# A change to a kernel

A Trainium2 kernel in Tile. Each change is traced through the code before it is run; then its result is given, and at the end why.

## The inputs

From the reference program:

~~~python
D_MODEL = 1024
BATCH = 1
SEQ = 1024
DEPTH = 1
CHUNK = 64
HEAD_DIM = 64
CONV_GROUPS = 8
CONV_DIM = CONV_GROUPS * HEAD_DIM
RWKV_HEADS = 8
RWKV_DIM = RWKV_HEADS * HEAD_DIM
MIX_DIM = CONV_DIM + RWKV_DIM
CONV_K = 3
DECAY_RANK = 64
ICLR_RANK = 64
GATE_RANK = 160
D_FF = 2816
RWKV_COLS = 3 * RWKV_DIM + DECAY_RANK + ICLR_RANK + GATE_RANK
IN_COLS = 3 * CONV_DIM + RWKV_COLS
RMS_EPS = 1e-6
GN_EPS = HEAD_DIM * 1e-5
PLE_DIM = 256
SWA_HEADS = 8
SWA_KV_HEADS = 2
SWA_GROUP = SWA_HEADS // SWA_KV_HEADS
WINDOW = 128
SWA_BLOCK = WINDOW
FOX_HEADS = 8
FOX_BLOCK = 128
D_FF_2 = 4 * D_MODEL
N_BRANCH = 2
SWA_Q = SWA_HEADS * HEAD_DIM
SWA_KV = SWA_KV_HEADS * HEAD_DIM
FOX_W = FOX_HEADS * HEAD_DIM
GATE_W = N_BRANCH * D_MODEL
SPLIT_POINTS = tuple(np.cumsum([SWA_Q, SWA_KV, SWA_KV, FOX_W, FOX_W, FOX_W, FOX_HEADS]).tolist())
D_IN = SPLIT_POINTS[-1] + GATE_W
_drawn_inputs = setup_inputs
def setup_inputs(seed=0):
    out = dict(first_inputs(seed))
    for name, value in second_inputs(seed + 1).items():
        if name != "x":
            out[name + "_2"] = value
    return out
def setup_inputs(seed=0):
    import zlib
    import numpy as np
    out = dict(_drawn_inputs(seed))
    spreads = {}
    factors = {'w2': 3.13,
     'a0': 3.302,
     'k_k': 5.714,
     'k_a': 5.447,
     'lnx_w': 5.952,
     'lnx_b': 8.0,
     'post_mix_g': 3.338,
     'pre_ffn_g': 3.315,
     'ffn_conv_b': 5.706,
     'post_ffn_g': 4.714,
     'g_mix_2': 8.0,
     'swa_sinks_2': 8.0,
     'g_mlp_2': 4.219,
     'g_ple_2': 8.0,
     'g_final_2': 2.878}
    for name, (base, spread) in spreads.items():
        noise = np.random.default_rng([zlib.crc32(name.encode()), seed]).standard_normal(out[name].shape)
        drawn = base * np.exp(spread * noise) if base else spread * noise
        out[name] = __import__('jax').numpy.asarray(drawn.astype(out[name].dtype))
    for name, factor in factors.items():
        out[name] = (out[name] * factor).astype(out[name].dtype)
    return out
~~~

## The kernel

This version passes the check below. Parts that the changes do not touch are left out, as marked.

~~~python
import math
from contextlib import ExitStack
import numpy as np
import concourse.bass as bass
import concourse.tile as tile
from concourse import mybir
from concourse.masks import make_identity
from concourse._compat import with_exitstack
F32 = mybir.dt.float32
F32R = mybir.dt.float32r
AF = mybir.ActivationFunctionType
ALU = mybir.AluOpType
AX = mybir.AxisListType
PSUM = bass.MemoryType.PSUM
D = 1024
NB = 8
H = 512
DC = math.exp(-0.5)
NEG = -1.0e30
CH1 = (5, 5, 4, 4, 4)
CH2 = (5, 5, 5, 5, 4, 4, 4)
BUFS = dict(am=2, q=10, t=32, nt=5, tp=14, tg=4, tr=1, mt=1, pr=1, nm=1, hst=1, xs=2, hw=2, wc=4, cd=2, sm=10, m4=4, edge=12)
PBUFS = dict(mm=3, sp=2, sc=2, sy=1)
class VecMap:
    def __init__(self, table):
        self.n, self.at = 0, {}
        for name, cols in table:
            self.at[name] = self.n
            self.n += cols
VM = VecMap((
    ("pre_mix_g", 8), ("conv_a_w", 12), ("shift_mu", 15), ("w0", 4), ("a0", 4), ("k_k", 4), ("k_a", 4),
    ("r_k", 4), ("lnx_w", 4), ("lnx_b", 4), ("post_mix_g", 8), ("pre_ffn_g", 8), ("ffn_conv_w", 132),
    ("ffn_conv_b", 44), ("post_ffn_g", 8), ("g_mix_2", 8), ("b_forget_2", 1), ("g_mlp_2", 8),
    ("g_ple_2", 8), ("g_final_2", 8),
))
class Tiles:
    def __init__(self, pool, bufs):
        self.pool, self.bufs = pool, bufs
    def __call__(self, tag, shape, dt=F32, name=None):
        return self.pool.tile(shape, dt, tag=tag, name=name or tag, bufs=self.bufs[tag])
class Kernel:
    def __init__(self, ctx, tc, vec):
        nc = self.nc = tc.nc
        e = ctx.enter_context
        c = self.const = e(tc.tile_pool(name="const", bufs=1))
        self.wp = e(tc.tile_pool(name="wp", bufs=2))
        self.tiny_pool = e(tc.tile_pool(name="tiny", bufs=2))
        self.a = Tiles(e(tc.tile_pool(name="act", bufs=1)), BUFS)
        self.p = Tiles(e(tc.tile_pool(name="psum", bufs=1, space=PSUM)), PBUFS)
        self.dp = e(tc.tile_pool(name="dram", bufs=1, space=bass.MemoryType.DRAM))
        self.vec = c.tile([128, VM.n], F32, name="vec")
        nc.sync.dma_start(out=self.vec, in_=vec)
        self.ident = c.tile([128, 128], F32, name="ident")
        make_identity(nc, self.ident)
        self.ones = c.tile([128, 128], F32R, name="ones_r")
        nc.vector.tensor_scalar(out=self.ones, in0=self.ident, scalar1=0.0, scalar2=1.0, op0=ALU.mult, op1=ALU.add)
    def t(self, name, dt=F32, tag="nt"):
        return self.a(tag, [128, H], dt, name)
    def q(self, name, dt=F32, shape=(128, 1024)):
        return self.a("q", list(shape), dt, name)
    def ps(self, tag, shape=(128, H), name=None):
        return self.p(tag, list(shape), F32, name or "ps_" + tag)
    def pair(self, tag="t", name="pr"):
        if tag == "q":
            x = self.q(name + "q", F32R, (128, 2, H))
            return x[:, 0], x[:, 1]
        return self.t(name + "h", F32R, tag), self.t(name + "l", F32R, tag)
    def dram(self, name, blocks):
        return self.dp.tile([blocks, 128, 1024], F32, name=name)
    def vc(self, name, i):
        c = VM.at[name] + i
        return self.vec[:, c:c + 1]
    def load(self, src, hf, name="ld", tag="nt"):
        x = self.t(name, tag=tag)
        self.nc.sync.dma_start(out=x, in_=src[:, hs(hf)])
        return x
    def split(self, src, pair):
        self.nc.scalar.copy(out=pair[0], in_=src)
        self.nc.vector.tensor_tensor(out=pair[1], in0=src, in1=pair[0], op=ALU.subtract)
    def load_w(self, wd, m, kb=8, cols=128):
        nc = self.nc
        raw = self.wp.tile([128, kb, cols], F32, tag="wr", name="wr")
        hi = self.wp.tile([128, kb, cols], F32R, tag="wh", name="wh")
        lo = self.wp.tile([128, kb, cols], F32R, tag="wl", name="wl")
        nc.sync.dma_start(out=raw, in_=wd[m])
        nc.scalar.copy(out=hi, in_=raw)
        nc.vector.tensor_tensor(out=lo, in0=raw, in1=hi, op=ALU.subtract)
        return hi, lo
    def mm3(self, w, x, hf, kb, cols=128, c0=0, n=H):
        ps = self.ps("mm")[:cols, :n]
        for j in range(kb):
            xh, xl = x[j][hf]
            for i, (a, b) in enumerate(((w[0], xh), (w[0], xl), (w[1], xh))):
                self.nc.tensor.matmul(
                    ps, lhsT=a[:, j, :cols], rhs=b[:, c0:c0 + n],
                    start=j == 0 and i == 0, stop=j == kb - 1 and i == 2)
        return ps
    def dense(self, wd, m, x, kb=8, halves=(0, 1), cols=128):
        w = self.load_w(wd, m, kb, cols)
        for hf in halves:
            yield hf, self.mm3(w, x, hf, kb, cols)
    def newton_rsqrt(self, v, q, th):
        nc = self.nc
        s, y, u = [self.tiny_pool.tile([128, 16], F32, tag=f"{th}{i}", name=f"tiny{i}")[:, :q] for i in range(1, 4)]
        nc.scalar.activation(out=s, in_=v, func=AF.Sqrt)
        nc.vector.reciprocal(y, s)
        nc.vector.tensor_tensor(out=u, in0=y, in1=y, op=ALU.mult)
        nc.vector.tensor_tensor(out=u, in0=u, in1=v, op=ALU.mult)
        nc.vector.tensor_scalar(out=u, in0=u, scalar1=-0.5, scalar2=1.5, op0=ALU.mult, op1=ALU.add)
        nc.vector.tensor_tensor(out=y, in0=y, in1=u, op=ALU.mult)
        return y
    def bcast_rsqrt(self, src, scale, add, op1=ALU.add, tag="nt"):
        nc = self.nc
        n = src.shape[-1]
        q = n // 32
        r = self.t("rs", tag=tag)[:, :n]
        nc.vector.transpose(out=r, in_=src)
        v = self.tiny_pool.tile([128, 16], F32, tag=tag + "0", name="tiny0")[:, :q]
        nc.vector.tensor_scalar(
            out=v, in0=r.rearrange("p (a b) -> p a b", b=32)[:, :, 0:1].rearrange("p a b -> p (a b)"),
            scalar1=scale, scalar2=add, op0=ALU.mult, op1=op1)
        y = self.newton_rsqrt(v, q, tag)
        nc.vector.transpose(
            out=r.rearrange("p (a b) -> p a b", b=32),
            in_=y.rearrange("p (a b) -> p a b", b=1).to_broadcast([128, q, 32]))
        return r
    def part_sum(self, x, lhs, tag="nt", ptag="sp"):
        n = x.shape[-1]
        pr = self.t("smh", F32R, tag)[:, :n], self.t("sml", F32R, tag)[:, :n]
        self.split(x, pr)
        ps = self.ps(ptag)[:, :n]
        self.nc.tensor.matmul(ps, lhsT=lhs, rhs=pr[0], start=True, stop=False)
        self.nc.tensor.matmul(ps, lhsT=lhs, rhs=pr[1], start=False, stop=True)
        return ps
    def rstd(self, srcs):
        nc = self.nc
        n = srcs[0].shape[-1]
        acc = None
        for s in srcs:
            sq = self.t("sq")[:, :n]
            nc.scalar.activation(out=sq, in_=s, func=AF.Square)
            if acc is not None:
                nc.vector.tensor_tensor(out=sq, in0=acc, in1=sq, op=ALU.add)
            acc = sq
        return self.bcast_rsqrt(self.part_sum(acc, self.ones), 1.0 / D, 1e-6)
    def norm_to(self, src, gname):
        nc = self.nc
        r = self.rstd(src)
        out = []
        for j in range(NB):
            x = self.t("xn")
            nc.vector.scalar_tensor_tensor(
                out=x, in0=src[j], scalar=self.vc(gname, j), in1=r, op0=ALU.mult, op1=ALU.mult)
            pr = self.pair(name="x")
            self.split(x, pr)
            out.append(pr)
        return out
    def norm_add(self, src, gname, res_d, hf):
        nc = self.nc
        r = self.rstd(src)
        for j in range(NB):
            x = self.load(res_d[j], hf, "res")
            nc.vector.scalar_tensor_tensor(
                out=src[j], in0=src[j], scalar=self.vc(gname, j), in1=r, op0=ALU.mult, op1=ALU.mult)
            nc.vector.tensor_tensor(out=src[j], in0=src[j], in1=x, op=ALU.add)
    def spill(self, src, dst, hf):
        for j in range(NB):
            self.nc.scalar.dma_start(out=dst[j][:, hs(hf)], in_=src[j])
    def load_pairs(self, srcs, hf, name="y", tag="t", tmp="nt"):
        out = []
        for s in srcs:
            x = self.load(s, hf, tag=tmp)
            pr = self.pair(tag, name)
            self.split(x, pr)
            out.append(pr)
        return out
def hs(hf):
    return slice(H * hf, H * hf + H)
def halves(x0, x1):
    return [list(p) for p in zip(x0, x1)]
def one(x, hf):
    return [{hf: p} for p in x]
class Mixer:
    def __init__(self, k, a, ya_d, yb_d):
        self.k, self.w, self.ya_d, self.yb_d = k, a, ya_d, yb_d
        nc = k.nc
        c = k.const
        self.d = {n: k.dram("d_" + n, 4) for n in ("sig", "aa", "g", "k", "r", "v")}
        self.d_l = k.dp.tile([8, 2, 16, 32, 32], F32, name="d_l")
        self.d_m = k.dp.tile([8, 2, 16, 8, 4, 32], F32, name="d_m")
        self.d_n = k.dp.tile([8, 4, 32, 32, 8], F32, name="d_n")
        self.hst = {}
        self.omu = c.tile([128, 15], F32, name="omu")
        self.oka = c.tile([128, 4], F32, name="oka")
        for t, n, name in ((self.omu, 15, "shift_mu"), (self.oka, 4, "k_a")):
            v = k.vec[:, VM.at[name]:VM.at[name] + n]
            nc.vector.tensor_scalar(out=t, in0=v, scalar1=-1.0, scalar2=1.0, op0=ALU.mult, op1=ALU.add)
        bo = k.t("bo")[:, 0:128]
        nc.vector.memset(bo, 0.0)
        nc.vector.memset(bo[0:64, 0:64], 1.0)
        nc.vector.memset(bo[64:128, 64:128], 1.0)
        self.bone = c.tile([128, 128], F32R, name="bone")
        nc.vector.tensor_copy(self.bone, bo)
        self.cmask = c.tile([128, H], F32, name="cmask")
        nc.vector.memset(self.cmask, 1.0)
        nc.vector.memset(self.cmask[:, 0:449:64], 0.0)
        self.amask = c.tile([128, 128], F32, name="amask")
        nc.gpsimd.memset(self.amask, 1.0)
        for p in (0, 64):
            for c0, base in ((0, -1), (64, 0)):
                blk = self.amask[p:p + 64, c0:c0 + 64]
                nc.gpsimd.affine_select(
                    out=blk, in_=blk, pattern=[[1, 64]], compare_op=ALU.is_ge, fill=0.0, base=base,
                    channel_multiplier=-1)
    def mix(self, blocks, mc, rows=128, tag="nt"):
        k = self.k
        nc = k.nc
        prev = None
        mu = k.vc("shift_mu", mc)[:rows]
        for hf, ps in blocks:
            o = k.t("mix", tag=tag)
            nc.scalar.activation(out=o[:rows], in_=ps, func=AF.Copy, scale=self.omu[:rows, mc:mc + 1])
            nc.vector.scalar_tensor_tensor(
                out=o[:rows, 1:], in0=ps[:, :-1], scalar=mu, in1=o[:rows, 1:], op0=ALU.mult, op1=ALU.add)
            if prev is not None:
                nc.vector.scalar_tensor_tensor(
                    out=o[:rows, 0:1], in0=prev, scalar=mu, in1=o[:rows, 0:1], op0=ALU.mult, op1=ALU.add)
            else:
                prev = k.a("m4", [128, 1], name="edge")[:rows]
                nc.scalar.copy(out=prev, in_=ps[:, H - 1:H])
            yield hf, o
    def low_rank(self, j, hf, name, terms, func, bias=None):
        k = self.k
        nc = k.nc
        ps = k.ps("mm", name="psl")
        for i, (w, x) in enumerate(terms):
            nc.tensor.matmul(ps, lhsT=w[:, 128 * j:128 * j + 128], rhs=x, start=i == 0, stop=i == len(terms) - 1)
        o = k.t("lo")
        if bias is not None:
            nc.scalar.activation(out=o, in_=ps, func=func, bias=k.vc(bias, j))
        else:
            nc.scalar.copy(out=o, in_=ps)
        nc.scalar.dma_start(out=self.d[name][j][:, hs(hf)], in_=o)
    def decay_rate(self, xn):
        k = self.k
        nc = k.nc
        w = k.t("wa_w", tag="tp")
        nc.sync.dma_start(out=w, in_=self.w["w2a2"])
        for hf, x in self.mix(k.dense(self.w["w_in1"], 24, xn), 12):
            nc.scalar.activation(out=x[0:64], in_=x[0:64], func=AF.Tanh)
            for j in range(4):
                self.low_rank(j, hf, "sig", [(w[0:64], x[0:64])], AF.Sigmoid, "w0")
                self.low_rank(j, hf, "aa", [(w[64:128], x[64:128])], AF.Sigmoid, "a0")
    def gate(self, xn):
        k = self.k
        nc = k.nc
        w = [k.t(n, tag="tg") for n in ("g2a_w", "g2b_w")]
        nc.sync.dma_start(out=w[0], in_=self.w["g2a"])
        nc.sync.dma_start(out=w[1][:32], in_=self.w["g2b"])
        g0 = {}
        for hf, x in self.mix(k.dense(self.w["w_in1"], 25, xn), 13, tag="tg"):
            nc.scalar.activation(out=x, in_=x, func=AF.Sigmoid)
            g0[hf] = x
        for hf, x in self.mix(k.dense(self.w["w_in1t"], 0, xn, cols=32), 14, rows=32):
            nc.scalar.activation(out=x[:32], in_=x[:32], func=AF.Sigmoid)
            for j in range(4):
                self.low_rank(j, hf, "g", [(w[0], g0[hf]), (w[1][:32], x[:32])], None)
    def krv(self, j, xn):
        for n, b in (("k", 1), ("r", 0), ("v", 2)):
            for hf, t in self.mix(self.k.dense(self.w["w_in1"], 12 + 4 * b + j, xn), 4 * b + j):
                self.k.nc.scalar.dma_start(out=self.d[n][j][:, hs(hf)], in_=t)
    def conv(self, j, xn):
# ... lines 273 to 276 left out
        for hf, ps in k.dense(w, j, xn):
            nc.scalar.copy(out=z[hf], in_=ps)
        for hf, ps in k.dense(w, 8 + j, xn):
            nc.vector.tensor_tensor(out=z[hf], in0=z[hf], in1=ps, op=ALU.mult)
            nc.scalar.activation(out=o[hf], in_=z[hf], func=AF.Copy, scale=cw(2))
            for i in (1, 2):
                nc.vector.scalar_tensor_tensor(
# ... lines 284 to 288 left out
        for hf, ps in k.dense(w, 4 + j, xn):
            nc.vector.tensor_tensor(out=o[hf], in0=o[hf], in1=ps, op=ALU.mult)
            nc.scalar.dma_start(out=self.ya_d[j][:, hs(hf)], in_=o[hf])
    def pre(self, u):
        k = self.k
        nc = k.nc
        j, hf = u
        d = self.d
        ch = lambda ap: ap.rearrange("p (c t) -> p c t", t=64)
        sig = k.load(d["sig"][j], hf, "sig", "tp")
        kt = k.load(d["k"][j], hf, "kt", "tp")
        aa = k.load(d["aa"][j], hf, "aa", "tp")
        rt = k.load(d["r"][j], hf, "rt", "tp")
        vt = k.load(d["v"][j], hf, "vt", "tp")
        cum = k.t("cum", tag="tp")
        nc.vector.tensor_tensor_scan(
            out=cum, data0=self.cmask, data1=sig, initial=0.0, op0=ALU.mult, op1=ALU.add)
        W, Wi = k.t("W", tag="tp"), k.t("Wi", tag="tp")
        nc.scalar.activation(out=W, in_=cum, func=AF.Exp, scale=-DC)
        nc.scalar.activation(out=Wi, in_=cum, func=AF.Exp, scale=DC)
        wc = k.a("wc", [128, 8])
        nc.scalar.copy(out=wc, in_=W[:, 63:512:64])
        sq = k.t("sq", tag="tp")
        nc.scalar.activation(out=sq, in_=kt, func=AF.Square, scale=k.vc("k_k", j))
        rn = k.bcast_rsqrt(k.part_sum(sq, self.bone, tag="tp"), 1.0, 1e-24, op1=ALU.max, tag="tp")
        kk = k.t("kk", tag="tp")
        nc.vector.scalar_tensor_tensor(out=kk, in0=kt, scalar=k.vc("k_k", j), in1=rn, op0=ALU.mult, op1=ALU.mult)
        ar = k.q("ar", shape=(128, 8, 2, 64))
        bk = k.q("bk", shape=(128, 8, 2, 64))
        nc.vector.scalar_tensor_tensor(
            out=ar[:, :, 0, 1:], in0=ch(kk)[:, :, 1:], scalar=-1.0, in1=ch(W)[:, :, :-1], op0=ALU.mult, op1=ALU.mult)
        nc.vector.tensor_scalar(
            out=ar[:, :, 0, 0:1], in0=ch(kk)[:, :, 0:1], scalar1=-1.0, scalar2=None, op0=ALU.mult)
        nc.vector.tensor_tensor(out=ar[:, :, 1, :], in0=ch(rt), in1=ch(W), op=ALU.mult)
        nc.vector.tensor_tensor(out=kk, in0=kk, in1=aa, op=ALU.mult)
        nc.vector.tensor_tensor(out=bk[:, :, 0, :], in0=ch(kk), in1=ch(Wi), op=ALU.mult)
        nc.scalar.activation(out=aa, in_=aa, func=AF.Identity, scale=k.vc("k_a", j), bias=self.oka[:, j:j + 1])
        nc.vector.tensor_tensor(out=aa, in0=aa, in1=kt, op=ALU.mult)
        nc.vector.tensor_tensor(out=bk[:, :, 1, :], in0=ch(aa), in1=ch(Wi), op=ALU.mult)
        nc.vector.scalar_tensor_tensor(
            out=aa, in0=rt, scalar=k.vc("r_k", j), in1=aa, op0=ALU.mult, op1=ALU.mult)
        bv = k.t("bv", tag="tp")
        nc.vector.tensor_tensor(out=bv, in0=k.part_sum(aa, self.bone, tag="tp"), in1=vt, op=ALU.mult)
        return u, ar, bk, vt, wc, bv
    def solve(self, st):
        k = self.k
        nc = k.nc
        (j, hf), ar, bk, vt, wc, bv = st
        ui = 2 * j + hf
        am = k.a("am", [128, 8, 2, 128], name="am")
        for g in range(2):
            for p in range(2):
                q = slice(64 * p, 64 * p + 64)
                ps = k.ps("sp", (128, 4, 128), "psA")
                for i in range(4):
                    nc.tensor.matmul(
                        ps[:, i, :], lhsT=bk[q, 4 * g + i].rearrange("p a t -> p (a t)"),
                        rhs=ar[q, 4 * g + i].rearrange("p a t -> p (a t)"), start=True, stop=True)
                nc.vector.tensor_tensor(
                    out=am[:, 4 * g:4 * g + 4, p], in0=ps,
                    in1=self.amask.rearrange("p (a t) -> p a t", a=1).to_broadcast([128, 4, 128]), op=ALU.mult)
        amu = am.rearrange("p c h t -> p (c h) t")
        d_l, d_m, d_n = self.d_l[ui], self.d_m[ui], self.d_n[ui]
        for b in range(2):
            nc.sync.dma_start(out=d_l[b].rearrange("u i t -> i u t"), in_=amu[32 * b:32 * b + 32, :, 32 * b:32 * b + 32])
        lt = k.q("lt", shape=(128, 32, 32))
        for r in range(4):
            nc.sync.dma_start(out=lt[32 * r:32 * r + 32], in_=d_l.rearrange("b u i t -> (b u) i t"))
        bt = k.q("bt", shape=(128, 8, 128))
        uv = k.q("uv", shape=(128, 8, 128))
        nc.gpsimd.memset(uv[0:64], 0.0)
        for g in range(2):
            ps = k.ps("sp", (128, 4, 128), "psB")
            for i in range(4):
                nc.tensor.transpose(ps[:, i], bk[:, 4 * g + i].rearrange("p a t -> p (a t)"), k.ident)
            nc.scalar.copy(out=bt[:, 4 * g:4 * g + 4], in_=ps)
        ps = k.ps("sp", (128, 4, 128), "psV")
        for i in range(4):
            nc.tensor.transpose(ps[:, i], vt[:, 128 * i:128 * i + 128], k.ident)
        for p in range(2):
            nc.scalar.copy(out=uv[64:128, p:7 + p:2], in_=ps[64 * p:64 * p + 64])
        nc.vector.memset(lt.rearrange("p a b -> p (a b)")[:, 0:31 * 33 + 1:33], 1.0)
        mt = k.a("mt", [128, 8, 32])
        nc.gpsimd.memset(mt, 0.0)
        for r in range(4):
            nc.gpsimd.memset(mt[32 * r:32 * r + 32].rearrange("p a b -> p (a b)")[:, r:r + 7 * 36 + 1:36], 1.0)
        pr = k.a("pr", [128, 8, 32])
        for t in range(1, 32):
            m = t // 4 + 1
            nc.vector.tensor_tensor(
                out=pr[:, 0:m, 0:t + 1], in0=mt[:, 0:m, 0:t + 1],
                in1=lt[:, 0:t + 1, t:t + 1].rearrange("p i o -> p o i").to_broadcast([128, m, t + 1]), op=ALU.mult)
            nc.vector.tensor_reduce(out=mt[:, 0:m, t:t + 1], in_=pr[:, 0:m, 0:t + 1], axis=AX.X, op=ALU.add)
        for r in range(4):
            nc.sync.dma_start(out=d_m[:, :, :, r].rearrange("b u s t -> (b u) s t"), in_=mt[32 * r:32 * r + 32])
        nm = k.a("nm", [128, 32, 8])
        nc.vector.tensor_copy(nm, mt.rearrange("p s t -> p t s"))
        nc.sync.dma_start(out=d_n.rearrange("r u t s -> (r u) t s"), in_=nm)
        for b in range(2):
            nc.sync.dma_start(
                out=amu[32 * b:32 * b + 32, :, 32 * b:32 * b + 32], in_=d_m[b].rearrange("u s r t -> (s r) u t"))
        return ar, am, bt, uv, wc, bv, d_n
    def chain(self, u, st):
        k = self.k
        nc = k.nc
        j, hf = u
        ar, am, bt, uv, wcs, bv, d_n = st
        amu = am.rearrange("p c h t -> p (c h) t")
        tr = k.a("tr", [64, 16, 4, 8])
        for r in range(4):
            nc.sync.dma_start(out=tr[0:32, :, r], in_=d_n[r, 0:16].rearrange("u t s -> t u s"))
        ps = k.ps("sc", (128, 16, 32), "psR")
        for x in range(16):
            nc.tensor.matmul(
                ps[32:64, x], lhsT=amu[0:32, x, 32:64], rhs=tr[0:32, x].rearrange("p r s -> p s r"),
                start=True, stop=True)
        nc.scalar.copy(out=tr[32:64].rearrange("p u r s -> p u (r s)"), in_=ps[32:64])
        ps = k.ps("sc", (128, 16, 32), "psT")
        for x in range(16):
            nc.tensor.matmul(
                ps[0:32, x], lhsT=tr[32:64, x].rearrange("p r s -> p (r s)"), rhs=amu[32:64, x, 32:64],
                start=True, stop=True)
        nc.scalar.copy(out=amu[0:32, :, 32:64], in_=ps[0:32])
        hst = k.a("hst", [128, 9, 64])
        if hf:
            nc.sync.dma_start(out=hst[:, 0], in_=self.hst[j])
        psy = k.ps("sy", (128, 8, 64), "psy")
        for c in range(8):
            first = hf == 0 and c == 0
            ps = k.ps("sc", (128, 64), "psX")
            xs = k.a("xs", [64, 128])
            for p in range(2):
                q = slice(64 * p, 64 * p + 64)
                nc.tensor.matmul(ps[q], lhsT=am[:, c, p, 0:64], rhs=uv[:, c, q], start=True, stop=first)
                if not first:
                    nc.tensor.matmul(ps[q], lhsT=ar[q, c, 0], rhs=hst[q, c], start=False, stop=True)
            for p in range(2):
                q = slice(64 * p, 64 * p + 64)
                nc.vector.tensor_copy(xs[:, q], ps[q])
            ps = k.ps("sc", (128, 128), "psU")
            for p in range(2):
                q = slice(64 * p, 64 * p + 64)
                nc.tensor.matmul(ps[0:64, q], lhsT=am[0:64, c, p, 0:64], rhs=xs[:, q], start=True, stop=True)
            nc.scalar.copy(out=uv[0:64, c], in_=ps[0:64])
            ps = k.ps("sc", (128, 64), "psH")
            for p in range(2):
                q = slice(64 * p, 64 * p + 64)
                nc.tensor.matmul(ps[q], lhsT=bt[:, c, q], rhs=uv[:, c, q], start=True, stop=True)
            wc = wcs[:, c:c + 1]
            if first:
                nc.vector.tensor_scalar(out=hst[:, 1], in0=ps, scalar1=wc, scalar2=None, op0=ALU.mult)
            else:
                hw = k.a("hw", [128, 64])
                nc.scalar.activation(out=hw, in_=hst[:, c], func=AF.Copy, scale=wc)
                nc.vector.scalar_tensor_tensor(
                    out=hst[:, c + 1], in0=ps, scalar=wc, in1=hw, op0=ALU.mult, op1=ALU.add)
            for p in range(2):
                q = slice(64 * p, 64 * p + 64)
                nc.tensor.matmul(psy[q, c], lhsT=uv[:, c, q], rhs=am[:, c, p, 64:128], start=True, stop=first)
                if not first:
                    nc.tensor.matmul(psy[q, c], lhsT=hst[q, c], rhs=ar[q, c, 1], start=False, stop=True)
        if not hf:
            self.hst[j] = k.dp.tile([128, 64], F32, name="d_h")
            nc.sync.dma_start(out=self.hst[j], in_=hst[:, 8])
        return psy, bv
    def post(self, u, psy, bv):
        k = self.k
        nc = k.nc
        j, hf = u
        y = k.t("y", tag="tg")
        nc.scalar.copy(out=y, in_=psy.rearrange("p c t -> p (c t)"))
        total = k.part_sum(y, self.bone, tag="tg", ptag="sy")
        nc.vector.scalar_tensor_tensor(out=y, in0=total, scalar=-1.0 / 64, in1=y, op0=ALU.mult, op1=ALU.add)
        sq = k.t("ysq", tag="tg")
        nc.scalar.activation(out=sq, in_=y, func=AF.Square)
        rs = k.bcast_rsqrt(k.part_sum(sq, self.bone, tag="tg", ptag="sy"), 1.0 / 64, 64e-5, tag="tg")
        nc.vector.scalar_tensor_tensor(out=y, in0=y, scalar=k.vc("lnx_w", j), in1=rs, op0=ALU.mult, op1=ALU.mult)
        nc.vector.scalar_tensor_tensor(out=y, in0=y, scalar=k.vc("lnx_b", j), in1=bv, op0=ALU.add, op1=ALU.add)
        gg = k.load(self.d["g"][j], hf, "gg", tag="tg")
        nc.vector.tensor_tensor(out=y, in0=y, in1=gg, op=ALU.mult)
        nc.scalar.dma_start(out=self.yb_d[j][:, hs(hf)], in_=y)
class GatedUp:
    def __init__(self, k, w, nff):
        self.k, self.w, self.nff = k, w, nff
        self.edge = {}
    def __call__(self, j, x, hvs):
        k, nff = self.k, self.nff
        nc = k.nc
        out, ts = {}, {}
        for part in (0, 1):
            m = part * nff + j
            c = lambda i: k.vc("ffn_conv_w", i * 2 * nff + m)
            for hf, ps in k.dense(self.w, m, x, halves=hvs):
                t = k.t("ft", tag="tg")
                nc.scalar.activation(out=t, in_=ps, func=AF.Identity, bias=k.vc("ffn_conv_b", m), scale=c(2))
                nc.vector.scalar_tensor_tensor(
                    out=t[:, 1:], in0=ps[:, :-1], scalar=c(1), in1=t[:, 1:], op0=ALU.mult, op1=ALU.add)
                nc.vector.scalar_tensor_tensor(
                    out=t[:, 2:], in0=ps[:, :-2], scalar=c(0), in1=t[:, 2:], op0=ALU.mult, op1=ALU.add)
                if hf == 0:
                    self.edge[m] = k.a("edge", [128, 2])
                    nc.scalar.copy(out=self.edge[m], in_=ps[:, H - 2:])
                else:
                    e = self.edge.pop(m)
                    nc.vector.scalar_tensor_tensor(
                        out=t[:, 0:1], in0=e[:, 1:2], scalar=c(1), in1=t[:, 0:1], op0=ALU.mult, op1=ALU.add)
                    nc.vector.scalar_tensor_tensor(
                        out=t[:, 0:2], in0=e, scalar=c(0), in1=t[:, 0:2], op0=ALU.mult, op1=ALU.add)
                if part == 0:
                    nc.scalar.activation(out=t, in_=t, func=AF.Gelu_apprx_tanh)
                    ts[hf] = t
                else:
                    nc.vector.tensor_tensor(out=t, in0=ts[hf], in1=t, op=ALU.mult)
                    out[hf] = k.pair(("q", "tp")[hf], "h")
                    k.split(t, out[hf])
        return out
class SquaredUp:
    def __init__(self, k, w):
        self.k, self.w = k, w
    def __call__(self, j, x, hvs):
        k = self.k
        out = {}
        for hf, ps in k.dense(self.w, j, x, halves=hvs):
            t = k.t("ft", tag="tg")
            k.nc.scalar.activation(out=t, in_=ps, func=AF.Relu)
            k.nc.vector.tensor_tensor(out=t, in0=t, in1=t, op=ALU.mult)
            out[hf] = k.pair(("q", "tp")[hf], "h")
            k.split(t, out[hf])
        return out
class Ffn:
    def __init__(self, k, up, w_dn, chunks, seed=None):
        self.k, self.up, self.w_dn, self.chunks = k, up, w_dn, chunks
        self.acc = None
        self.seed = seed
        self.first = {}
    def begin(self, x, hf, js):
        for j in js:
            self.first.setdefault(j, {}).update(self.up(j, x, (hf,)))
    def alloc(self):
        k = self.k
        acc = []
        for m in range(NB):
            if m < 4:
                if m % 2 == 0:
                    am = k.a("am", [128, 2, 1024], name="acc")
                t = am[:, m % 2]
            else:
                t = k.q("acc")
            acc.append(t)
            if self.seed is not None:
                k.nc.sync.dma_start(out=t, in_=self.seed[m])
        self.acc = acc
    def down(self, ci, hid, hvs, fresh):
        k = self.k
        for m in range(NB):
            for hf, ps in k.dense(self.w_dn[ci], m, hid, kb=len(hid), halves=hvs):
                o = self.acc[m][:, hs(hf)]
                if fresh:
                    k.nc.scalar.copy(out=o, in_=ps)
                else:
                    k.nc.vector.tensor_tensor(out=o, in0=o, in1=ps, op=ALU.add)
    def run(self, x, finish):
        n = self.chunks
        j0 = 0
        for ci in range(len(n)):
            js = range(j0, j0 + n[ci])
            j0 += n[ci]
            if ci < len(n) - 1:
                hid = [self.first[j] for j in js] if ci == 0 else [self.up(j, x, (0, 1)) for j in js]
                if ci == 0:
                    self.alloc()
                self.down(ci, hid, (0, 1), ci == 0 and self.seed is None)
            else:
                for hf in range(2):
                    hid = [self.up(j, x, (hf,)) for j in js]
                    self.down(ci, hid, (hf,), False)
                    finish(hf, [t[:, hs(hf)] for t in self.acc])
class Attention:
    def __init__(self, k, a, xn, sw_d, fx_d, gt_d, mask):
        self.k, self.w, self.xn = k, a, xn
        self.sw_d, self.fx_d, self.gt_d = sw_d, fx_d, gt_d
        self.d_c = k.dp.tile([8, 1024], F32, name="d_c")
        nc = k.nc
        self.sinks = k.const.tile([128, 8], F32, name="sinks")
        nc.sync.dma_start(out=self.sinks, in_=a["sinks"][0:1, :].to_broadcast([128, 8]))
        self.cmsk = mask
        nc.gpsimd.memset(self.cmsk, 0.0)
        nc.gpsimd.affine_select(
            out=self.cmsk, in_=self.cmsk, pattern=[[-1, 128]], compare_op=ALU.is_ge, fill=NEG, base=0,
            channel_multiplier=1)
    def gate(self, m, hvs):
        k = self.k
        for hf, ps in k.dense(self.w["w_in2g"], m, self.xn, halves=hvs):
            g = k.t("gt", tag="tp")
            k.nc.scalar.activation(out=g, in_=ps, func=AF.Tanh, scale=0.5)
            k.nc.scalar.dma_start(out=self.gt_d[m][:, hs(hf)], in_=g)
    def forget(self):
        k = self.k
        nc = k.nc
        z, e, l = [k.q(n)[:8] for n in ("fz", "fe", "fl")]
        for hf, ps in k.dense(self.w["w_in2f"], 0, self.xn, cols=8):
            nc.scalar.activation(out=z[:, hs(hf)], in_=ps, func=AF.Identity, bias=k.vc("b_forget_2", 0)[:8])
        nc.scalar.activation(out=e, in_=z, func=AF.Abs)
        nc.scalar.activation(out=e, in_=e, func=AF.Exp, scale=-1.0)
        nc.vector.tensor_scalar(out=z, in0=z, scalar1=-1.0, scalar2=0.0, op0=ALU.mult, op1=ALU.max)
        nc.scalar.activation(out=l, in_=e, func=AF.Ln, bias=1.0)
        nc.vector.tensor_tensor(out=z, in0=z, in1=l, op=ALU.add)
        nc.vector.tensor_scalar(out=l, in0=e, scalar1=1.0, scalar2=None, op0=ALU.add)
# ... lines 597 to 602 left out
    def values(self, m):
# ... lines 604 to 607 left out
        for hf, ps in k.dense(self.w["w_in2"], m, self.xn):
            v = k.t("v")
            nc.scalar.copy(out=v, in_=ps)
            pt = k.ps("sp", (128, 4, 128), "psv")
            for i in range(4):
                nc.tensor.transpose(pt[:, i], v[:, 128 * i:128 * i + 128], k.ident)
            k.split(pt, (h[:, 4 * hf:4 * hf + 4], l[:, 4 * hf:4 * hf + 4]))
        return h, l
    def queries(self, m):
        k = self.k
        nc = k.nc
        s = k.a("am", [128, 2, 1024], F32R, "qs")
        for hf, ps in k.dense(self.w["w_in2"], m, self.xn):
            for e in range(2):
                own, other = slice(64 * e, 64 * e + 64), slice(64 - 64 * e, 128 - 64 * e)
                nc.scalar.activation(out=s[own, e, hs(hf)], in_=ps[own], func=AF.Copy, scale=0.125)
                nc.vector.scalar_tensor_tensor(
                    out=s[other, e, hs(hf)], in0=ps[own], scalar=0.125, in1=s[own, e, hs(hf)],
                    op0=ALU.mult, op1=ALU.subtract)
        return s
# ... lines 628 to 632 left out
        for hf, ps in k.dense(self.w["w_in2"], m, self.xn):
# ... lines 634 to 641 left out
    def small(self, n=1):
        return self.k.a("sm", [128, n], name="sm")
# ... lines 644 to 658 left out
    def swa_block(self, kv, i, qs, kh, kl, v, bias):
# ... lines 660 to 663 left out
        m, nm, sm, es = [self.small(4) for _ in range(4)]
        sc = k.q("S", shape=(128, 4, 256))
        for b in range(2):
            ps = k.ps("sc", (128, 2, 256), "pss")
# ... lines 668 to 687 left out
        return sc, lo, n
    def swa_pv(self, kv, i, v, sc, lo, n):
        k = self.k
        nc = k.nc
        po = k.ps("sy", (128, 2, 256), "pso")[0:64]
        nkb = n // 128
        for b in range(nkb):
            pt = k.ps("sp", (128, 4, 128), "pst")
# ... lines 696 to 707 left out
        nc.scalar.copy(out=y, in_=po)
# ... lines 709 to 712 left out
    def fox_bias(self, j):
        cs = []
        for e in range(2):
            c = self.k.q("cb")
            self.k.nc.sync.dma_start(out=c, in_=self.d_c[2 * j + e:2 * j + e + 1, :].to_broadcast([128, 1024]))
            cs.append(c)
        return cs
    def fox_scores(self, st, g):
# ... lines 721 to 737 left out
                    ps = k.ps("sc", name="pss")[:, :n]
# ... lines 739 to 763 left out
        return out
    def fox_pv(self, j, v, g, sc):
        k = self.k
        nc = k.nc
        po = k.ps("sy", (128, 2, 256), "pso")[0:64]
# ... lines 769 to 773 left out
                pt = k.ps("sp", (128, 4, 128), "pst")
# ... lines 775 to 788 left out
        nc.scalar.copy(out=y, in_=po)
# ... lines 790 to 793 left out
        def filler(n=1):
            for _ in range(n):
                if gates:
                    self.gate(*gates.pop(0))
# ... lines 798 to 834 left out
    def __init__(self, k, a, sw_d, fx_d, gt_d, res_d, h_d):
        self.k, self.w, self.gt_d, self.res_d, self.h_d = k, a, gt_d, res_d, h_d
        self.y_d = [sw_d[j] for j in range(4)] + [fx_d[j] for j in range(4)]
    def load(self, hf):
        return one(self.k.load_pairs(self.y_d, hf), hf)
# ... lines 840 to 857 left out
        src = []
# ... lines 859 to 865 left out
def ple_proj(k, a, pj_d):
    p = halves(*[k.load_pairs([a["p"][0], a["p"][1]], hf, "p", "q", "tg") for hf in range(2)])
    for m in range(NB):
        for hf, ps in k.dense(a["w_pp"], m, p, kb=2):
            o = k.t("pj", tag="tg")
            k.nc.scalar.copy(out=o, in_=ps)
            k.nc.scalar.dma_start(out=pj_d[m][:, hs(hf)], in_=o)
def ple(k, a, xn, hf, acc, pj_d, out, pieces):
    nc = k.nc
    for c0, n in pieces:
# ... lines 876 to 885 left out
        src = [acc[m][:, ts] for m in range(NB)]
# ... lines 887 to 893 left out
def tile_blocks(ctx, tc, a, out):
# ... lines 895 to 907 left out
    def w_out(hf):
        y = one(k.load_pairs([ya_d[j] for j in range(4)] + [yb_d[j] for j in range(4)], hf), hf)
        src = []
        for m in range(NB):
            for _, ps in k.dense(a["w_out"], m, y, halves=(hf,)):
                t = k.t("mx", tag=("t", "tp")[hf])
                nc.scalar.copy(out=t, in_=ps)
                src.append(t)
        return src
    def w_out_norm(src, hf):
        k.norm_add(src, "post_mix_g", a["x"], hf)
        k.spill(src, h_d, hf)
        for j, p in enumerate(k.norm_to(src, "pre_ffn_g")):
            ff_in[j][hf] = p
    hold = {}
    def w_out0():
        hold["src"] = w_out(0)
# ... lines 925 to 941 left out
        psy, bv = mixer.chain(units[i], st)
# ... lines 943 to 956 left out
    def finish1(hf, src):
        k.norm_add(src, "post_ffn_g", h_d, hf)
        k.spill(src, h2_d, hf)
        for j, p in enumerate(k.norm_to(src, "g_mix_2")):
            at_in[j][hf] = p
# ... lines 962 to 968 left out
        src = br.run(y, hf)
# ... lines 970 to 976 left out
    def finish2(hf, src):
        for j, p in enumerate(k.norm_to(src, "g_ple_2")):
            pl_in[j][hf] = p
    ff2.run(ff_in, finish2)
    ple(k, a, pl_in, 0, ff2.acc, pj_d, out, ((0, 512),))
    ple(k, a, pl_in, 1, ff2.acc, pj_d, out, ((0, 256), (256, 256)))
def _blocks(w, cols=128):
    kk, m = w.shape
    return np.ascontiguousarray(w.reshape(kk // 128, 128, m // cols, cols).transpose(2, 1, 0, 3))
def _feature_major(x):
    return np.ascontiguousarray(x.T).reshape(-1, 128, x.shape[0])
def _chunks(w, sizes):
    out, j = [], 0
    for n in sizes:
        out.append(_blocks(w[128 * j:128 * (j + n)]))
        j += n
    return out
def _vectors(inputs):
    v = np.zeros((128, VM.n), np.float32)
    for name, c in VM.at.items():
        x = np.asarray(inputs[name]).reshape(-1)
        n = -(-x.size // 128)
        b = np.zeros(n * 128, x.dtype)
        b[:x.size] = x
        v[:, c:c + n] = b.reshape(n, 128).T
    return v
# ... lines 1003 to 1028 left out
def kernel(**inputs):
# ... lines 1030 to 1033 left out
    def dram(name, x):
        if isinstance(x, list):
            return [dram(f"{name}_{n}", y) for n, y in enumerate(x)]
        arrays[f"in_{name}"] = x
        return nc.dram_tensor(f"in_{name}", x.shape, mybir.dt.from_np(x.dtype), kind="ExternalInput").ap()
    a = {n: dram(n, x) for n, x in lay_out(inputs).items()}
    out = nc.dram_tensor("out_0", (8, 128, 1024), F32, kind="ExternalOutput").ap()
# ... lines 1041 to 1045 left out
~~~

## The check

Each version is built for the chip and then run in the instruction-level simulator with its race detector on. The run must end, and the outputs must be finite and agree with the reference within bounds. A version can fail by a data race, a semaphore race, a deadlock, NaN or inf, wrong values, a read of memory that it has not written, or a refusal by the build. The simulator fills memory that was never written with NaN and refuses most reads of bytes that still belong to an earlier tile. Tile gives a tile its slot at its first write; tiles of one tag take their slots in the order in which the code first writes them, while other ready work may be reordered; a deadlock over slots is found when the kernel is built.

## Change 1, to the kernel above

~~~diff
--- before.py
+++ after.py
@@ -19,7 +19,7 @@
 NEG = -1.0e30
 CH1 = (5, 5, 4, 4, 4)
 CH2 = (5, 5, 5, 5, 4, 4, 4)
-BUFS = dict(am=2, q=10, t=32, nt=5, tp=14, tg=4, tr=1, mt=1, pr=1, nm=1, hst=1, xs=2, hw=2, wc=4, cd=2, sm=10, m4=4, edge=12)
+BUFS = dict(am=2, q=10, t=32, nt=5, tp=14, tg=4, tr=1, mt=1, pr=1, nm=1, hst=1, xs=2, wc=4, cd=2, sm=10, m4=4, edge=12)
 PBUFS = dict(mm=3, sp=2, sc=2, sy=1)
 class VecMap:
     def __init__(self, table):
@@ -52,8 +52,16 @@
         nc.sync.dma_start(out=self.vec, in_=vec)
         self.ident = c.tile([128, 128], F32, name="ident")
         make_identity(nc, self.ident)
-        self.ones = c.tile([128, 128], F32R, name="ones_r")
-        nc.vector.tensor_scalar(out=self.ones, in0=self.ident, scalar1=0.0, scalar2=1.0, op0=ALU.mult, op1=ALU.add)
+        self.ones = c.tile([128, 1], F32, name="ones")
+        nc.vector.memset(self.ones, 1.0)
+        self.heads = c.tile([128, 2], F32, name="heads")
+        self.bone = c.tile([128, 128], F32, name="bone")
+        nc.vector.memset(self.bone, 0.0)
+        nc.vector.memset(self.heads, 0.0)
+        for p in range(2):
+            q = slice(64 * p, 64 * p + 64)
+            nc.vector.memset(self.bone[q, q], 1.0)
+            nc.vector.memset(self.heads[q, p:p + 1], 1.0)
     def t(self, name, dt=F32, tag="nt"):
         return self.a(tag, [128, H], dt, name)
     def q(self, name, dt=F32, shape=(128, 1024)):
@@ -109,28 +117,32 @@
         nc.vector.tensor_scalar(out=u, in0=u, scalar1=-0.5, scalar2=1.5, op0=ALU.mult, op1=ALU.add)
         nc.vector.tensor_tensor(out=y, in0=y, in1=u, op=ALU.mult)
         return y
-    def bcast_rsqrt(self, src, scale, add, op1=ALU.add, tag="nt"):
+    def rsqrt_sum(self, x, cols, scale, add, op1=ALU.add, th="nt", ptag="sp"):
         nc = self.nc
-        n = src.shape[-1]
-        q = n // 32
-        r = self.t("rs", tag=tag)[:, :n]
-        nc.vector.transpose(out=r, in_=src)
-        v = self.tiny_pool.tile([128, 16], F32, tag=tag + "0", name="tiny0")[:, :q]
-        nc.vector.tensor_scalar(
-            out=v, in0=r.rearrange("p (a b) -> p a b", b=32)[:, :, 0:1].rearrange("p a b -> p (a b)"),
-            scalar1=scale, scalar2=add, op0=ALU.mult, op1=op1)
-        y = self.newton_rsqrt(v, q, tag)
-        nc.vector.transpose(
-            out=r.rearrange("p (a b) -> p a b", b=32),
-            in_=y.rearrange("p (a b) -> p a b", b=1).to_broadcast([128, q, 32]))
+        n = x.shape[-1]
+        nh, nb = cols.shape[-1], n // 128
+        q = nh * nb
+        ps = self.ps(ptag)[:, :q]
+        for i in range(nb):
+            nc.tensor.matmul(
+                ps[:, nh * i:nh * i + nh], lhsT=x[:, 128 * i:128 * i + 128], rhs=cols, start=True, stop=True)
+        v = self.tiny_pool.tile([128, 16], F32, tag=th + "0", name="tiny0")[:, :q]
+        nc.vector.tensor_scalar(out=v, in0=ps, scalar1=scale, scalar2=add, op0=ALU.mult, op1=op1)
+        y = self.newton_rsqrt(v, q, th)
+        if nh > 1:
+            yb = self.t("yb", tag=th)[:, :n]
+            nc.scalar.copy(
+                out=yb.rearrange("p (a b) -> p a b", a=q),
+                in_=y.rearrange("p (a b) -> p a b", b=1).to_broadcast([128, q, n // q]))
+        r = self.ps(ptag)[:, :n]
+        for i in range(nb):
+            blk = slice(128 * i, 128 * i + 128)
+            yi = yb[:, blk] if nh > 1 else y[:, i:i + 1].to_broadcast([128, 128])
+            nc.tensor.transpose(r[:, blk], yi, self.ident)
         return r
-    def part_sum(self, x, lhs, tag="nt", ptag="sp"):
-        n = x.shape[-1]
-        pr = self.t("smh", F32R, tag)[:, :n], self.t("sml", F32R, tag)[:, :n]
-        self.split(x, pr)
-        ps = self.ps(ptag)[:, :n]
-        self.nc.tensor.matmul(ps, lhsT=lhs, rhs=pr[0], start=True, stop=False)
-        self.nc.tensor.matmul(ps, lhsT=lhs, rhs=pr[1], start=False, stop=True)
+    def head_sum(self, x, ptag="sp"):
+        ps = self.ps(ptag)
+        self.nc.tensor.matmul(ps, lhsT=self.bone, rhs=x, start=True, stop=True)
         return ps
     def rstd(self, srcs):
         nc = self.nc
@@ -142,7 +154,7 @@
             if acc is not None:
                 nc.vector.tensor_tensor(out=sq, in0=acc, in1=sq, op=ALU.add)
             acc = sq
-        return self.bcast_rsqrt(self.part_sum(acc, self.ones), 1.0 / D, 1e-6)
+        return self.rsqrt_sum(acc, self.ones, 1.0 / D, 1e-6)
     def norm_to(self, src, gname):
         nc = self.nc
         r = self.rstd(src)
@@ -195,12 +207,6 @@
         for t, n, name in ((self.omu, 15, "shift_mu"), (self.oka, 4, "k_a")):
             v = k.vec[:, VM.at[name]:VM.at[name] + n]
             nc.vector.tensor_scalar(out=t, in0=v, scalar1=-1.0, scalar2=1.0, op0=ALU.mult, op1=ALU.add)
-        bo = k.t("bo")[:, 0:128]
-        nc.vector.memset(bo, 0.0)
-        nc.vector.memset(bo[0:64, 0:64], 1.0)
-        nc.vector.memset(bo[64:128, 64:128], 1.0)
-        self.bone = c.tile([128, 128], F32R, name="bone")
-        nc.vector.tensor_copy(self.bone, bo)
         self.cmask = c.tile([128, H], F32, name="cmask")
         nc.vector.memset(self.cmask, 1.0)
         nc.vector.memset(self.cmask[:, 0:449:64], 0.0)
@@ -310,7 +316,7 @@
         nc.scalar.copy(out=wc, in_=W[:, 63:512:64])
         sq = k.t("sq", tag="tp")
         nc.scalar.activation(out=sq, in_=kt, func=AF.Square, scale=k.vc("k_k", j))
-        rn = k.bcast_rsqrt(k.part_sum(sq, self.bone, tag="tp"), 1.0, 1e-24, op1=ALU.max, tag="tp")
+        rn = k.rsqrt_sum(sq, k.heads, 1.0, 1e-24, op1=ALU.max, th="tp")
         kk = k.t("kk", tag="tp")
         nc.vector.scalar_tensor_tensor(out=kk, in0=kt, scalar=k.vc("k_k", j), in1=rn, op0=ALU.mult, op1=ALU.mult)
         ar = k.q("ar", shape=(128, 8, 2, 64))
@@ -328,7 +334,7 @@
         nc.vector.scalar_tensor_tensor(
             out=aa, in0=rt, scalar=k.vc("r_k", j), in1=aa, op0=ALU.mult, op1=ALU.mult)
         bv = k.t("bv", tag="tp")
-        nc.vector.tensor_tensor(out=bv, in0=k.part_sum(aa, self.bone, tag="tp"), in1=vt, op=ALU.mult)
+        nc.vector.tensor_tensor(out=bv, in0=k.head_sum(aa), in1=vt, op=ALU.mult)
         return u, ar, bk, vt, wc, bv
     def solve(self, st):
         k = self.k
@@ -422,26 +428,21 @@
                 nc.tensor.matmul(ps[q], lhsT=am[:, c, p, 0:64], rhs=uv[:, c, q], start=True, stop=first)
                 if not first:
                     nc.tensor.matmul(ps[q], lhsT=ar[q, c, 0], rhs=hst[q, c], start=False, stop=True)
+            nc.vector.tensor_copy(xs[:, 0:64], ps[0:64])
+            nc.vector.tensor_copy(xs[:, 64:128], ps[64:128])
+            ps = k.ps("sc", (128, 128), "psU")[0:64]
             for p in range(2):
                 q = slice(64 * p, 64 * p + 64)
-                nc.vector.tensor_copy(xs[:, q], ps[q])
-            ps = k.ps("sc", (128, 128), "psU")
+                nc.tensor.matmul(ps[:, q], lhsT=am[0:64, c, p, 0:64], rhs=xs[:, q], start=True, stop=True)
+            nc.scalar.copy(out=uv[0:64, c], in_=ps)
+            ps = k.ps("sc", (128, 64), "psH")
+            if not first:
+                nc.tensor.matmul(ps, lhsT=k.ident, rhs=hst[:, c], start=True, stop=False, skip_group_check=True)
             for p in range(2):
                 q = slice(64 * p, 64 * p + 64)
-                nc.tensor.matmul(ps[0:64, q], lhsT=am[0:64, c, p, 0:64], rhs=xs[:, q], start=True, stop=True)
-            nc.scalar.copy(out=uv[0:64, c], in_=ps[0:64])
-            ps = k.ps("sc", (128, 64), "psH")
-            for p in range(2):
-                q = slice(64 * p, 64 * p + 64)
-                nc.tensor.matmul(ps[q], lhsT=bt[:, c, q], rhs=uv[:, c, q], start=True, stop=True)
-            wc = wcs[:, c:c + 1]
-            if first:
-                nc.vector.tensor_scalar(out=hst[:, 1], in0=ps, scalar1=wc, scalar2=None, op0=ALU.mult)
-            else:
-                hw = k.a("hw", [128, 64])
-                nc.scalar.activation(out=hw, in_=hst[:, c], func=AF.Copy, scale=wc)
-                nc.vector.scalar_tensor_tensor(
-                    out=hst[:, c + 1], in0=ps, scalar=wc, in1=hw, op0=ALU.mult, op1=ALU.add)
+                nc.tensor.matmul(
+                    ps[q], lhsT=bt[:, c, q], rhs=uv[:, c, q], start=first, stop=True, skip_group_check=True)
+            nc.scalar.activation(out=hst[:, c + 1], in_=ps, func=AF.Copy, scale=wcs[:, c:c + 1])
             for p in range(2):
                 q = slice(64 * p, 64 * p + 64)
                 nc.tensor.matmul(psy[q, c], lhsT=uv[:, c, q], rhs=am[:, c, p, 64:128], start=True, stop=first)
@@ -457,11 +458,11 @@
         j, hf = u
         y = k.t("y", tag="tg")
         nc.scalar.copy(out=y, in_=psy.rearrange("p c t -> p (c t)"))
-        total = k.part_sum(y, self.bone, tag="tg", ptag="sy")
+        total = k.head_sum(y, "sy")
         nc.vector.scalar_tensor_tensor(out=y, in0=total, scalar=-1.0 / 64, in1=y, op0=ALU.mult, op1=ALU.add)
         sq = k.t("ysq", tag="tg")
         nc.scalar.activation(out=sq, in_=y, func=AF.Square)
-        rs = k.bcast_rsqrt(k.part_sum(sq, self.bone, tag="tg", ptag="sy"), 1.0 / 64, 64e-5, tag="tg")
+        rs = k.rsqrt_sum(sq, k.heads, 1.0 / 64, 64e-5, th="tg", ptag="sy")
         nc.vector.scalar_tensor_tensor(out=y, in0=y, scalar=k.vc("lnx_w", j), in1=rs, op0=ALU.mult, op1=ALU.mult)
         nc.vector.scalar_tensor_tensor(out=y, in0=y, scalar=k.vc("lnx_b", j), in1=bv, op0=ALU.add, op1=ALU.add)
         gg = k.load(self.d["g"][j], hf, "gg", tag="tg")
~~~

### Trace

1. The hunks, in order.
- `BUFS`: drops tag `hw`.
- `Kernel.__init__`: `ones` becomes [128,1] F32; new const tiles `heads` [128,2] and `bone` [128,128] F32, written by VectorE memsets.
- `bcast_rsqrt` becomes `rsqrt_sum`: two PSUM tiles of tag `ptag` (`ps`, `r`), tiny tile `v`, SBUF tile `yb` of tag `th`, PE transposes. `part_sum` becomes `head_sum`: one F32 matmul with `bone`.
- `rstd`: calls `rsqrt_sum` with `ones`; `r` now sits in PSUM tag `sp`.
- `Mixer.__init__`: its `bo` and `bone` are removed.
- `pre`: `rn` from `rsqrt_sum` with `heads` (tags `tp`, `sp`); `bv` from `head_sum`.
- `chain`: `xs` copies unrolled, `psU` sliced at once, `psH` seeded by an identity matmul, `hst[:, c + 1]` written by ScalarE, `hw` gone.
- `post`: `head_sum` and `rsqrt_sum` on tag `sy`, SBUF tag `tg`.

2. Removed names. The only printed use of `hw` is deleted, and the three printed uses of `self.bone` in `Mixer` are all replaced. `ones` changes shape and dtype; its printed user is `rstd` alone. Whether `ple`, `swa_block` or `fox_scores` call `ones`, `part_sum` or `bcast_rsqrt` is in lines left out.

3. Constants. `memset(self.bone, 0.0)` and `memset(self.heads, 0.0)` cover every byte, then p=0 writes `bone[0:64,0:64]` and `heads[0:64,0]`, p=1 writes `bone[64:128,64:128]` and `heads[64:128,1]`. All are written in the constructor, ahead of any read. Growth is 8 bytes of `heads` per partition before padding, against a smaller `ones` and no `hw`.

4. `rsqrt_sum` with `ones`: n=512, nh=1, nb=4, q=4. Trip i=0 writes `ps[:, 0:1]`, i=3 writes `ps[:, 3:4]`; out[m,0] is the sum over partitions of `x[:, 128i+m]`, so tokens lie on partitions. Does each `start=True` destroy the earlier columns in the bank? The Trainium skill, "PSUM — Partial Sum Buffer", states that such a matmul clears bits and not data; nothing accumulates here, and `in0=ps` reads only the four written columns. Then `y[:, i:i + 1].to_broadcast([128, 128])` has [token, f] = y[token, i], and its transpose gives `r[f, 128i + token]`, the same factor on every feature row. The values are right. The Trainium skill does not say whether a zero-step operand of a transpose or a one-column F32 matmul is accepted; no printed line shows a refusal, and this stays an open risk. With n=256 in `ple`, nb=2 and q=2 also fit.

5. `rsqrt_sum` with `heads`: nh=2, nb=4, q=8, n//q=64. Trip 0 writes columns 0:2, trip 3 columns 6:8, so column 2i+h is block i, head h. The copy gives `yb[p, 64a + b] = y[p, a]`. Block i=1 is columns 128:256, a=2 for the first 64 and a=3 for the next 64. After the transpose, `r[f, 128 + m] = y[m, 2 + f//64]`: token m of block 1, head of feature f. That matches what `bone` produced before. All 512 columns of `yb` and of `r` are written.

6. PSUM operands. `r` is now PSUM. In `norm_to`, `in0=src[j]`, `in1=r`: `src` is SBUF in `w_out` (`t = k.t("mx", ...)`) and in `finish1`/`finish2` (slices of `acc`), so one PSUM input only. In `pre`, `in0=kt` is SBUF with `in1=rn`; in `post`, `in0=y` is SBUF with `in1=rs`; `bv` has `head_sum` in PSUM and `vt` in SBUF. No GpSimd or DMA instruction touches `r` in the printed lines.

7. Slots of `sp` (2). In `rsqrt_sum`, `ps` is last read by the `tensor_scalar` into `v`, before `y` exists, so `r` never waits on something that needs `r`. `r` then lives through eight readers. Does the loop need another `sp` tile? `norm_to` takes `xn` (`nt`) and pairs (`t`), `norm_add` takes `res` (`nt`); neither takes PSUM. In `w_out_norm` the second `rstd` needs `src` after `norm_add`, whose reads free the first `r`. In `pre` the order is `ps`, `rn`, `head_sum`; `rn` is freed by the `kk` write, which precedes `aa`. Pressure on `nt` falls, since `smh`, `sml` and `rs` are gone.

8. Slot of `sy` (1). Order in a unit: `psy`, `total`, `ps`, `r`. `psy` is freed by `nc.scalar.copy(out=y, ...)`; `total` by the subtraction into `y`; `ps` by the write of `v`; `r` by the `lnx_w` multiply. Each tile's last reader depends only on earlier tiles. The next `psy` waits for that multiply, which needs nothing from the next `chain`. How `tile_blocks` interleaves these calls is left out. Tag `tg` (4): `y`, `ysq`, `yb`, `gg` are four tiles where six were taken before. Tag `tp` loses `smh`, `sml`, `rs` and a second pair, and gains `yb`.

9. `head_sum`: out[m,t] sums `bone[k,m]·x[k,t]`, the head total on each of its 64 rows; N=512 fp32 is 2 KiB, one bank. Both operands are F32, the pairing `low_rank` also issues, and no float32r tile is read unrounded.

10. `chain`, `xs` and `psU`: the same accesses as the removed loop, with `ps[:, q]` equal to the former `ps[0:64, q]`.

11. `psH`. Old value: `ps·wc + hst[c]·wc`. New value: `(hst[c] + btᵀ·uv)·wc`, equal up to rounding.
- hf=0, c=0: `first` is true, no seed; p=0 starts on partitions 0:64, p=1 on 64:128, different quadrants; `hst[:, 1]` is written.
- hf=0, c=1: the identity matmul reads `hst[:, 1]`, written in trip 0, with `start=True` over 128 partitions by 64 columns. It clears the bits in four quadrants and sets them on columns 0:64. Both `start=False` matmuls hit columns 0:64 and therefore add.
- hf=1, c=0: the seed reads `hst[:, 0]`, written by `dma_start(out=hst[:, 0], in_=self.hst[j])`.
- c=7: reads `hst[:, 7]`, writes `hst[:, 8]`, which the closing DMA stores for hf=0.
Could another start land between seed and adds? `psH` holds its own bank, and `psX`, `psU`, `psy` are other tiles. Is the seed written first? The Trainium skill, "TensorE: Matmul & The Clock Gate", states that matmuls start and end in program order. All three contract over 128 rows, so they share one row tile. The seed passes through the PE, which the PSUM page names as the safe way for a non-zero seed. The two `stop=True` flags have no effect on the data, and `skip_group_check=True` is on all three.

12. New ScalarE write of `hst[:, c + 1]`. It reads `ps` from PSUM with pointer scale `wcs[:, c:c + 1]`, written in `pre`. Its neighbour is the `uv` copy from `psU`, another bank. Its readers are the matmuls of trip c+1 on the same tile and, for c=7 with hf=0, the closing DMA, dependencies Tile tracks; no manual semaphore was removed with `hw`.

13. Weighing. No step found a wrong index, an unwritten read or a slot cycle. What remains is a possible refusal of the zero-step transpose operand or the narrow F32 matmul, and unseen callers of the removed helpers; neither is shown by printed lines. The riskiest new access is the accumulation onto `psH` with `start=first`, closed by `nc.tensor.matmul(ps, lhsT=k.ident, rhs=hst[:, c], start=True, ...)`, which covers the same partitions and columns. The version is expected to pass.

Verdict before the run: it passes the check (chance of passing: 73 in 100).

### Result

The version passed the check.

## Why change 1 passed

A near version failed with a data race:

~~~text
PsumBankConflict: PSUM bank conflict (core 0): PE WRITE(psX_1426) and the earlier PE WRITE(psX_1426) both use PSUM bank 6, partitions 0-31, and nothing orders them: the earlier instruction is PE instruction #672 and engine PE is only synchronized with PE instructions through #666. PSUM collision: two Tensor Engine matmuls from different row tiles (stationary operands at SBUF partitions 0 and 64, tiling mode 64x64) write the same PSUM bank quadrant (partitions 0-63 and 0-63) without ordering. The PE array runs different row tiles of one tiling mode concurrently; on trn2 this is NRT error 1004 (PSUM_COLLISION) at 4 or more fp32 columns per matmul and silently wrong sums at 1-2 columns.
[cut]
~~~

From that version to this one:

~~~diff
--- before.py
+++ after.py
@@ -422,12 +422,13 @@
         for c in range(8):
             first = hf == 0 and c == 0
-            ps = k.ps("sc", (128, 128), "psX")[0:64]
+            ps = k.ps("sc", (128, 64), "psX")
             xs = k.a("xs", [64, 128])
             for p in range(2):
                 q = slice(64 * p, 64 * p + 64)
-                nc.tensor.matmul(ps[:, q], lhsT=am[:, c, p, 0:64], rhs=uv[:, c, q], start=True, stop=first)
+                nc.tensor.matmul(ps[q], lhsT=am[:, c, p, 0:64], rhs=uv[:, c, q], start=True, stop=first)
                 if not first:
-                    nc.tensor.matmul(ps[:, q], lhsT=ar[q, c, 0], rhs=hst[q, c], start=False, stop=True)
-            nc.vector.tensor_copy(xs, ps)
+                    nc.tensor.matmul(ps[q], lhsT=ar[q, c, 0], rhs=hst[q, c], start=False, stop=True)
+            nc.vector.tensor_copy(xs[:, 0:64], ps[0:64])
+            nc.vector.tensor_copy(xs[:, 64:128], ps[64:128])
             ps = k.ps("sc", (128, 128), "psU")[0:64]
             for p in range(2):
~~~

The places most open to a break were the PSUM writes in `chain`. For `psH`, the seed `nc.tensor.matmul(ps, lhsT=k.ident, rhs=hst[:, c], start=True, ...)` covers 128 partitions by 64 columns, so both later matmuls add, and all three contract over 128 rows.

For `psX`, the products with `lhsT=ar[q, c, 0]` have stationary operands at SBUF partitions 0 and 64. The deciding rule comes from the message and from the Trainium skill, "PSUM — Partial Sum Buffer": different row tiles of one tiling mode must not write one bank quadrant unordered, even in disjoint columns. The near version wrote `ps[:, q]` of a `[0:64]` slice, putting both heads on partitions 0-63 of bank 6; #672 and its partner are likely those two `ar` matmuls. This version keeps `ps[q]`, as the passing kernel did: head 0 on partitions 0:64, head 1 on 64:128, separate quadrants, paid for with two `xs` copies. `psU` may share partitions because both stationary operands are `am[0:64, ...]`.

The message forbids a shared quadrant; the page also quotes a vendor guide that forbids a shared bank. The simulator pass does not settle that on the chip (not run).

The trace in hindsight. Step 11 was right: seed and adds cover the same partitions and columns in one row tile. Two counts in the trace are false, and neither bears on the verdict. Step 2 counts three printed uses of `self.bone` in `Mixer`, but the printed calls are four, two in `pre` and two in `post`. Step 8 counts six `tg` tiles before the change, but `post` took eight: `y`, `ysq`, `rs`, `gg` and two `smh`/`sml` pairs. Step 10 closed `xs` and `psU` on "the same accesses as the removed loop", passed over the unchanged `psX` matmuls, and never asked about row tiles; the protection is `ps[q]` for `psX` and `am[0:64, ...]` for `psU`. Steps 2 and 8 rested on left-out lines, step 4 on unknown builder behaviour. The result settles that the build accepts the zero-step transpose operand and the one-column F32 matmul, that no executed line calls `part_sum` or `bcast_rsqrt`, and that the interleaving of `sy`, `sp` and `tg` has no slot cycle. Those operands on the chip: not run.

To carry over. When a change re-lays a PSUM tile written by per-head matmuls, list each matmul's tiling mode, stationary start partition and output partitions: unordered matmuls from different row tiles of one tiling mode need different quadrants or banks, and disjoint columns do not suffice.
